# A change to a kernel

A Trainium2 kernel in Tile. Each change is traced through the code before it is run; then its result is given, and at the end why.

## The inputs

From the reference program:

~~~python
D_MODEL = 1024
BATCH = 1
SEQ = 1024
DEPTH = 2
CHUNK = 64
Q_BLOCK = 128
N_MIXERS = 2
ATTN_HEADS = 8
ATTN_HEAD_DIM = D_MODEL // (2 * ATTN_HEADS)
ATTN_V_DIM = 2 * ATTN_HEAD_DIM
ROPE_THETA = 10000.0
LAMBDA_STD = 0.1
D_RNN = D_MODEL
RG_BLOCK = 256
RG_HEADS = D_RNN // RG_BLOCK
CONV_WIDTH = 4
RG_C = 8.0
D_FF = 4 * D_MODEL
NORM_EPS = 1e-6
SUBLN_EPS = 1e-5
kernel_name = "hybrid_diffattn_rglru_streaming"
_first_inputs = setup_inputs
_narrow_inputs = setup_inputs
~~~

The reference program's inputs, by name, type and shape:

~~~text
x: float32 [1, 1024, 1024]
mix_norm_g: float32 [2, 1024]
mlp_norm_g: float32 [2, 1024]
attn_w_qkv: float32 [1, 1024, 3072]
attn_w_o: float32 [1, 1024, 1024]
attn_lq1: float32 [1, 64]
attn_lk1: float32 [1, 64]
attn_lq2: float32 [1, 64]
attn_lk2: float32 [1, 64]
attn_subln_g: float32 [1, 128]
rec_w_x: float32 [1, 1024, 1024]
rec_w_y: float32 [1, 1024, 1024]
rec_conv_w: float32 [1, 4, 1024]
rec_conv_b: float32 [1, 1024]
rec_w_a: float32 [1, 4, 256, 256]
rec_b_a: float32 [1, 1024]
rec_w_i: float32 [1, 4, 256, 256]
rec_b_i: float32 [1, 1024]
rec_lambda: float32 [1, 1024]
rec_w_o: float32 [1, 1024, 1024]
mlp_w1: float32 [2, 1024, 4096]
mlp_w2: float32 [2, 4096, 1024]
final_norm_g: float32 [1024]
~~~

## The kernel

This version passes the check below.

~~~python
import math
from contextlib import ExitStack
import numpy as np
import concourse.bass as bass
import concourse.tile as tile
from concourse import mybir
from concourse.masks import make_identity
F32 = mybir.dt.float32
F32R = mybir.dt.float32r
AF = mybir.ActivationFunctionType
ALU = mybir.AluOpType
AX = mybir.AxisListType
P = 128
D = 1024
S = 1024
NK = D // P
NT = S // P
H = 8
HD = 64
DFF = 4096
CH = 512
EPS = 1e-6
SUBLN_EPS = 1e-5
LAMBDA_INIT = 0.8 - 0.6 * math.exp(-0.3 * 0)
NEG = -3.0e38
def rope_tables():
    inv = np.float32(1.0) / np.power(10000.0, np.arange(0, HD, 2) / HD).astype(np.float32)
    ang = np.arange(S, dtype=np.float32)[:, None] * inv[None, :]
    cos = np.cos(ang.astype(np.float64)).astype(np.float32).T
    sin = np.sin(ang.astype(np.float64)).astype(np.float32).T
    c = np.concatenate([cos, cos, cos, cos], axis=0)
    s = np.concatenate([-sin, sin, -sin, sin], axis=0)
    return np.ascontiguousarray(c), np.ascontiguousarray(s)
class Trunk:
    def __init__(self, ctx, tc, ins, out):
        self.tc, self.nc, self.ins, self.out = tc, tc.nc, ins, out
        self.const = ctx.enter_context(tc.tile_pool(name="const", bufs=1))
        self.big = ctx.enter_context(tc.tile_pool(name="big", bufs=1))
        self.small = ctx.enter_context(tc.tile_pool(name="small", bufs=4))
        self.dram = ctx.enter_context(tc.tile_pool(name="dram", bufs=1, space=bass.MemoryType.DRAM))
        self.ps = ctx.enter_context(tc.tile_pool(name="ps", bufs=1, space=bass.MemoryType.PSUM))
        self.ps1 = ctx.enter_context(tc.tile_pool(name="ps1", bufs=2, space=bass.MemoryType.PSUM))
        self.n = 0
        self.turn = 0
        self.w_lo = None
    def t4(self, name, dt=F32, shape=(P, 1024), tag="T"):
        self.n += 1
        return self.big.tile(list(shape), dt, tag=tag, name=f"{name}_{self.n}", bufs=BUFS[tag])
    def raw(self, src, shape):
        t = self.t4("raw", F32, shape, "R")
        self.nc.sync.dma_start(out=t, in_=src)
        return t
    def sm(self, name, w, bufs=4):
        return self.small.tile([P, w], F32, tag=name, name=name, bufs=bufs)
    def acc2(self):
        self.n += 1
        return self.ps.tile([P, 1024], F32, tag="S", name=f"acc_{self.n}", bufs=2)
    def accg(self):
        self.n += 1
        return self.ps.tile([P, 512], F32, tag="G", name=f"acg_{self.n}", bufs=2)
    def acc1(self):
        self.n += 1
        return self.ps1.tile([P, 512], F32, tag="B", name=f"acb_{self.n}")
    def split(self, src, shape, name, tag="T", hi_eng=None, lo_eng=None):
        nc = self.nc
        hi = self.t4(name + "h", F32R, shape, tag)
        lo = self.t4(name + "l", F32R, shape, tag)
        if hi_eng is None:
            nc.scalar.activation(out=hi, in_=src, func=AF.Copy)
        else:
            hi_eng.tensor_copy(out=hi, in_=src)
        (lo_eng or nc.vector).tensor_tensor(out=lo, in0=src, in1=hi.bitcast(F32), op=ALU.subtract)
        return hi, lo
    def mm3(self, out, lh, ll, rh, rl, start, stop):
        mm = self.nc.tensor.matmul
        mm(out, lh, rh, start=start, stop=False)
        mm(out, lh, rl, start=False, stop=False)
        mm(out, ll, rh, start=False, stop=stop)
    def w_cols(self, w, c0):
        raw = self.raw(w[:, c0 : c0 + P].rearrange("(k p) m -> p k m", p=P), (P, NK, P))
        return self.split(raw, (P, NK, P), "w", "W", lo_eng=self.w_lo)
    def setup(self):
        nc, ins, c = self.nc, self.ins, self.const
        self.ident = c.tile([P, P], F32, name="ident")
        make_identity(nc, self.ident)
        self.ones = c.tile([P, 1], F32, name="ones")
        nc.vector.memset(self.ones, 1.0)
        self.mhalf = c.tile([P, NT], F32, name="mhalf")
        nc.vector.memset(self.mhalf, -0.5)
        warm = c.tile([P, 1], F32, name="warm")
        nc.scalar.activation(out=warm, in_=self.ones, func=AF.Square)
    def load_columns(self, names, part):
        nc, ins, c = self.nc, self.ins, self.const
        rows = self.t4("rows", F32, (P, P))
        at = 0
        for name in names:
            src = ins[name]
            src = src.rearrange("o a (k p) -> (o a k) p", p=P) if len(src.shape) == 3 else src.rearrange("a (k p) -> (a k) p", p=P)
            n = src.shape[0]
            nc.sync.dma_start(out=rows[at : at + n], in_=src)
            self.col[name] = (part, at)
            at += n
        ps = self.acc1()
        nc.tensor.transpose(ps[:, :at], rows[:at], self.ident[:at, :at])
        cols = c.tile([P, at], F32, name=f"cols{part}")
        nc.vector.tensor_copy(out=cols, in_=ps[:, :at])
        self.cols.append(cols)
    def vec(self, name, k, n=1):
        part, at = self.col[name]
        return self.cols[part][:, at + k : at + k + n]
    def lambda_full(self):
        nc, ins = self.nc, self.ins
        l4 = self.t4("l4", F32, (P, 4, HD))
        for i, n in enumerate(("attn_lq1", "attn_lk1", "attn_lq2", "attn_lk2")):
            nc.sync.dma_start(out=l4[:, i, :], in_=ins[n].to_broadcast([P, HD]))
        pr = self.t4("lpr", F32, (P, 2, HD))
        nc.vector.tensor_tensor(out=pr, in0=l4[:, 0::2, :], in1=l4[:, 1::2, :], op=ALU.mult)
        sm = self.sm("lsum", 2, 1)
        nc.vector.tensor_reduce(out=sm, in_=pr, axis=AX.X, op=ALU.add)
        base = self.sm("lbase", 2, 1)
        nc.vector.memset(base, math.e)
        ex = self.sm("lexp", 2, 1)
        nc.gpsimd.tensor_tensor(out=ex, in0=base, in1=sm, op=ALU.pow)
        self.neglam = self.const.tile([P, 1], F32, name="neglam")
        nc.vector.scalar_tensor_tensor(out=self.neglam, in0=ex[:, 1:2], scalar=LAMBDA_INIT, in1=ex[:, 0:1],
                                       op0=ALU.subtract, op1=ALU.subtract)
    def rsqrt_small(self, src, scale, eps, w):
        nc = self.nc
        ms = self.sm("ms", w)
        nc.vector.tensor_scalar(out=ms, in0=src, scalar1=scale, scalar2=eps, op0=ALU.mult, op1=ALU.add)
        r = self.sm("rstd", w)
        nc.gpsimd.tensor_tensor(out=r, in0=ms, in1=self.mhalf[:, :w], op=ALU.pow)
        return r
    def load_rows(self, t, tag):
        xt = self.t4("xt", tag=tag)
        self.nc.sync.dma_start(out=xt, in_=self.ins["x"][0][t * P : (t + 1) * P, :])
        return xt
    def turn_rows(self, t, xt):
        nc = self.nc
        ts = slice(t * P, (t + 1) * P)
        mid = self.t4("xm", F32, (P, 4, P))
        kept = self.t4("xk", F32, (P, NK, P))
        for half, ps in ((0, self.acc2()), (4, self.accg())):
            for k in range(4):
                nc.tensor.transpose(ps[:, k * P : (k + 1) * P], xt[:, (half + k) * P : (half + k + 1) * P], self.ident)
            for k in range(4):
                src, g = ps[:, k * P : (k + 1) * P], self.vec("mix_norm_g", half + k)
                hi, lo = self.xg[half + k][0][:, ts], self.xg[half + k][1][:, ts]
                if half == 0:
                    nc.vector.tensor_scalar(out=hi, in0=src, scalar1=g, scalar2=None, op0=ALU.mult)
                    nc.vector.scalar_tensor_tensor(out=lo, in0=src, scalar=g, in1=hi.bitcast(F32), op0=ALU.mult, op1=ALU.subtract)
                else:
                    m = mid[:, k, :]
                    nc.scalar.activation(out=m, in_=src, func=AF.Copy, scale=g)
                    nc.scalar.activation(out=hi, in_=m, func=AF.Copy)
                    nc.gpsimd.tensor_tensor(out=lo, in0=m, in1=hi.bitcast(F32), op=ALU.subtract)
            nc.vector.tensor_copy(out=kept[:, half : half + 4, :], in_=ps.rearrange("p (k c) -> p k c", c=P)[:, 0:4, :])
        nc.sync.dma_start(out=self.xT.rearrange("(k p) c -> p k c", p=P)[:, :, ts], in_=kept)
    def row_stats(self, t, xt):
        nc = self.nc
        sq = self.t4("xsq")
        nc.scalar.activation(out=sq, in_=xt, func=AF.Square, accum_out=self.ss[:, t : t + 1])
        ms = self.sm("ms", 1)
        nc.vector.tensor_scalar(out=ms, in0=self.ss[:, t : t + 1], scalar1=1.0 / D, scalar2=EPS, op0=ALU.mult, op1=ALU.add)
        nc.gpsimd.tensor_tensor(out=self.rs[:, t : t + 1], in0=ms, in1=self.mhalf[:, :1], op=ALU.pow)
    def scaled_split(self, src, col, hi, lo):
        nc = self.nc
        nc.scalar.activation(out=hi, in_=src, func=AF.Copy, scale=col)
        nc.vector.scalar_tensor_tensor(out=lo, in0=src, scalar=col, in1=hi.bitcast(F32), op0=ALU.mult, op1=ALU.subtract)
    def norm_begin(self):
        self.new_xg = [None] * NK
        self.ssacc = None
    def norm_block(self, k, x, gname, g0):
        nc = self.nc
        hi, lo = self.t4("xgh", F32R), self.t4("xgl", F32R)
        self.scaled_split(x, self.vec(gname, g0 + k), hi, lo)
        self.new_xg[k] = (hi, lo)
        if self.ssacc is None:
            self.ssacc = self.t4("ssacc")
            nc.scalar.activation(out=self.ssacc, in_=x, func=AF.Square)
        else:
            sq = self.t4("sq")
            nc.scalar.activation(out=sq, in_=x, func=AF.Square)
            nc.vector.tensor_tensor(out=self.ssacc, in0=self.ssacc, in1=sq, op=ALU.add)
    def parts_begin(self):
        self.sx, self.z = [None] * 4, [None] * NK
        self.xD = [self.dram.tile([P, S], F32, name=f"x{self.n}_{m}") for m in range(NK)]
        self.ssacc = None
    def parts_block(self, k, gname, g0):
        nc = self.nc
        x = self.x[k]
        nc.sync.dma_start(out=self.xD[k], in_=x)
        z = self.z[k] = self.t4("z")
        nc.scalar.activation(out=z, in_=x, func=AF.Copy, scale=self.vec(gname, g0 + k))
        if self.ssacc is None:
            self.ssacc = self.t4("ssacc")
            nc.scalar.activation(out=self.ssacc, in_=x, func=AF.Square)
        else:
            sq = self.t4("sq")
            nc.scalar.activation(out=sq, in_=x, func=AF.Square)
            nc.gpsimd.tensor_tensor(out=self.ssacc, in0=self.ssacc, in1=sq, op=ALU.add)
        i = k % 4
        b, d = self.z[i], self.z[i + 4]
        if b is None or d is None:
            return
        l, r = slice(0, CH), slice(CH, S)
        t12, t34 = self.t4("t12"), self.t4("t34")
        sub = lambda out, x, y: nc.vector.tensor_tensor(out=out, in0=x, in1=y, op=ALU.subtract)
        sub(t12[:, l], b[:, r], b[:, l])
        sub(t12[:, r], d[:, r], t12[:, l])
        sub(t34[:, l], d[:, r], b[:, r])
        sub(t34[:, r], t12[:, r], d[:, l])
        b11 = self.t4("b11", F32R, (P, 2, CH))
        nc.scalar.activation(out=b11[:, 0], in_=b[:, l], func=AF.Copy)
        nc.vector.tensor_tensor(out=b11[:, 1], in0=b[:, l], in1=b11[:, 0].bitcast(F32), op=ALU.subtract)
        h2, l2 = self.split(d, (P, S), "b2", lo_eng=nc.gpsimd)
        h12, l12 = self.split(t12, (P, S), "t12")
        h34, l34 = self.split(t34, (P, S), "t34")
        self.sx[i] = {"B11": (b11[:, 0], b11[:, 1]), "B21": (h2[:, l], l2[:, l]), "B22": (h2[:, r], l2[:, r]),
                      "T1": (h12[:, l], l12[:, l]), "T2": (h12[:, r], l12[:, r]),
                      "T3": (h34[:, l], l34[:, l]), "T4": (h34[:, r], l34[:, r])}
    def spread(self, r):
        nc = self.nc
        rb = self.t4("rstdb")
        for half in range(2):
            pb = self.acc1()
            for j in range(4):
                t = half * 4 + j
                nc.tensor.matmul(pb[:, j * P : (j + 1) * P], r[:, t : t + 1].to_broadcast([P, P]), self.ident,
                                 start=True, stop=True)
            nc.scalar.activation(out=rb[:, half * CH : (half + 1) * CH], in_=pb, func=AF.Copy)
        return rb
    def norm_later(self):
        nc = self.nc
        ssacc = self.ssacc
        got, cols = [], []
        def columns():
            ps = self.acc1()
            for j in range(NT):
                nc.tensor.matmul(ps[:, j : j + 1], ssacc[:, j * P : (j + 1) * P], self.ones, start=True, stop=True)
            cols.append(self.rsqrt_small(ps[:, :NT], 1.0 / D, EPS, NT))
        def get():
            if not got:
                if not cols:
                    columns()
                got.append(self.spread(cols[0]))
            return got[0]
        get.columns = columns
        return get
    def gemm_steps(self, w, xs, sel, evict, tag=None):
        wh, wl = w
        n = len(xs)
        mm = self.nc.tensor.matmul
        if tag is None:
            self.turn += 1
            tag = "SSG"[self.turn % 3]
        if tag == "S":
            groups = [(self.acc2(), slice(0, S))]
        else:
            groups = [(self.accg(), slice(half * CH, (half + 1) * CH)) for half in range(2)]
        for ps, span in groups:
            parts = [(slice(c - span.start, c - span.start + CH), slice(c, c + CH)) for c in range(span.start, span.stop, CH)]
            for k, (xh, xl) in enumerate(xs):
                a, b = wh[:, k, sel], wl[:, k, sel]
                for pc, cs in parts:
                    mm(ps[:, pc], a, xh[:, cs], start=(k == 0), stop=False)
                    mm(ps[:, pc], a, xl[:, cs], start=False, stop=False)
                for pc, cs in parts:
                    mm(ps[:, pc], b, xh[:, cs], start=False, stop=(k == n - 1))
                if k == n - 1:
                    evict(span, ps)
                yield len(parts)
    def gemm_block(self, w, xs, sel, evict):
        for _ in self.gemm_steps(w, xs, sel, evict):
            pass
    def proj_block(self, w, c0, evict):
        self.gemm_block(self.w_cols(w, c0), self.xg, slice(0, P), evict)
    def load_begin(self):
        nc = self.nc
        self.xg = [(self.t4("xgh", F32R), self.t4("xgl", F32R)) for _ in range(NK)]
        self.oT = [[self.dram.tile([P, S], F32, name=f"o{p}T{h}") for p in "hl"] for h in range(H - 1)]
        self.xT = self.dram.tile([D, S], F32, name="xT")
        self.ss = self.const.tile([P, NT], F32, name="ss0")
        self.rs = self.const.tile([P, NT], F32, name="rs0")
        self.v = []
    def v_weights(self, c):
        w = self.ins["attn_w_qkv"][0]
        return [self.raw(w[k2 * 256 : (k2 + 1) * 256, 2 * D + c * CH : 2 * D + (c + 1) * CH]
                         .rearrange("(k p) m -> p k m", p=P), (P, 2, CH)) for k2 in range(NK // 2)]
    def v_begin(self):
        nc = self.nc
        self.rows = [self.load_rows(0, "T")]
        raws = self.v_weights(0)
        self.rows.append(self.load_rows(1, "T"))
        parts = [self.split(raws[0], (P, 2, CH), "wv", lo_eng=nc.gpsimd)]
        self.turn_rows(0, self.rows[0])
        parts += [self.split(raw, (P, 2, CH), "wv") for raw in raws[1:]]
        self.turn_rows(1, self.rows[1])
        return parts
    def project_v(self, c, parts):
        nc = self.nc
        vt = [self.t4("v", F32, (P, 2, CH)) for _ in range(NT // 2)]
        rows = self.rows
        for t in range(NT):
            ts = slice(t * P, (t + 1) * P)
            ps = self.acc1()
            if c == 0 and t + 2 < NT:
                rows.append(self.load_rows(t + 2, "R"))
            for k in range(NK):
                wh, wl = parts[k // 2]
                xh, xl = self.xg[k]
                self.mm3(ps, xh[:, ts], xl[:, ts], wh[:, k % 2, :], wl[:, k % 2, :], k == 0, k == NK - 1)
            if c == 0:
                if t + 2 < NT:
                    self.turn_rows(t + 2, rows[t + 2])
                self.row_stats(t, rows[t])
            nc.scalar.activation(out=vt[t // 2][:, t % 2, :], in_=ps, func=AF.Copy, scale=self.rs[:, t : t + 1])
            if c and self.held:
                self.held.pop(0)()
        self.v.append(vt)
    def load_rope(self):
        nc = self.nc
        cos, sin = rope_tables()
        self.cos, self.sin = self.t4("cos"), self.t4("sin")
        nc.sync.dma_start(out=self.cos, in_=nc.inline_tensor(cos, name="rope_cos").ap())
        nc.sync.dma_start(out=self.sin, in_=nc.inline_tensor(sin, name="rope_sin").ap())
        rb = self.spread(self.rs)
        nc.vector.tensor_tensor(out=self.cos, in0=self.cos, in1=rb, op=ALU.mult)
        nc.gpsimd.tensor_tensor(out=self.sin, in0=self.sin, in1=rb, op=ALU.mult)
    def swap_halves(self, q):
        sw = self.t4("sw")
        for d in range(4):
            s = d ^ 1
            self.nc.sync.dma_start(out=sw[d * 32 : d * 32 + 32], in_=q[s * 32 : s * 32 + 32])
        return sw
    def rope(self, q, sw, then):
        nc = self.nc
        def add():
            nc.vector.tensor_tensor(out=q, in0=q, in1=sw, op=ALU.add)
            then()
        self.aside(RS, lambda: nc.vector.tensor_tensor(out=q, in0=q, in1=self.cos, op=ALU.mult))
        self.aside(RS, lambda: nc.vector.tensor_tensor(out=sw, in0=sw, in1=self.sin, op=ALU.mult))
        self.aside(RS, add)
    def parts_of(self, q, then):
        nc = self.nc
        h, l = self.t4("qkh", F32R), self.t4("qkl", F32R)
        nc.scalar.activation(out=h, in_=q, func=AF.Copy)
        def low():
            nc.vector.tensor_tensor(out=l, in0=q, in1=h.bitcast(F32), op=ALU.subtract)
            then(h, l)
        self.aside(RL, low)
    def stacked(self, name, first, second, c):
        t = self.t4(name, F32R)
        a, b = ROWS[c]
        self.nc.gpsimd.dma_start(out=t.bitcast(F32)[a], in_=first.bitcast(F32)[a])
        self.nc.gpsimd.dma_start(out=t.bitcast(F32)[b], in_=second.bitcast(F32)[a])
        return t
    def proj_steps(self, h, kind, w, tag):
        t = self.t4(kind)
        scale = HD ** -0.5 if kind == "q" else 1.0
        def evict(cs, ps):
            self.nc.scalar.activation(out=t[:, cs], in_=ps, func=AF.Copy, scale=scale)
        yield from self.gemm_steps(w, self.xg, slice(0, P), evict, tag)
        sw = self.swap_halves(t)
        def stack(hi, lo):
            if kind == "q":
                self.qk[h][0] = [self.stacked("qs", hi, lo, c) for c in range(2)]
            else:
                self.qk[h][1:] = [[self.stacked("ks", *p, c) for c in range(2)] for p in ((hi, lo), (lo, hi))]
        self.rope(t, sw, lambda: self.parts_of(t, stack))
    def scores(self, h, i):
        nc = self.nc
        n = (i + 1) * P
        qs, k1, k2 = self.qk[h]
        sums = self.sm("sums", 2)
        nmax = self.sm("nmax", 2)
        p = [self.t4("p"), self.t4("p")]
        cols = slice(i * P, (i + 1) * P)
        def products(c, out):
            for c0 in range(0, n, CH):
                c1 = min(n, c0 + CH)
                nc.tensor.matmul(out[:, c0:c1], qs[c][:, cols], k2[c][:, c0:c1], start=True, stop=False)
                nc.tensor.matmul(out[:, c0:c1], qs[c][:, cols], k1[c][:, c0:c1], start=False, stop=True)
        def exps(c, src):
            nc.scalar.activation(out=p[c][:, :n], in_=src, func=AF.Exp, bias=nmax[:, c : c + 1],
                                 accum_out=sums[:, c : c + 1])
        if n <= CH:
            ps = self.acc2().rearrange("p (c n) -> p c n", c=2)
            for c in range(2):
                products(c, ps[:, c, :])
            nc.vector.memset(ps[0:64, :, n - 64 : n], NEG)
            nc.vector.tensor_reduce(out=nmax, in_=ps[:, :, :n], axis=AX.X, op=ALU.max, negate=True)
            second = lambda: exps(1, ps[:, 1, :n])
            exps(0, ps[:, 0, :n])
        else:
            pss = []
            for c in range(2):
                ps = self.acc2()
                products(c, ps)
                nc.vector.memset(ps[0:64, n - 64 : n], NEG)
                nc.vector.tensor_reduce(out=nmax[:, c : c + 1], in_=ps[:, :n], axis=AX.X, op=ALU.max, negate=True)
                pss.append(ps)
            second = lambda: exps(1, pss[1][:, :n])
            exps(0, pss[0][:, :n])
        return p, sums, second
    def combine(self, i, p, sums):
        nc = self.nc
        n = (i + 1) * P
        r = self.sm("rsum", 2, 8)
        nc.vector.reciprocal(out=r, in_=sums)
        f = self.sm("fac", 1)
        nc.vector.scalar_tensor_tensor(out=f, in0=sums[:, 0:1], scalar=r[:, 1:2], in1=self.neglam, op0=ALU.mult, op1=ALU.mult)
        nc.vector.scalar_tensor_tensor(out=p[0][:, :n], in0=p[1][:, :n], scalar=f, in1=p[0][:, :n], op0=ALU.mult, op1=ALU.add)
        return p[0], r
    def keys_first(self, i, a):
        nc = self.nc
        aT = self.t4("aT")
        outs = []
        for j0 in range(0, i + 1, 4):
            j1 = min(i + 1, j0 + 4)
            ps = self.acc1()
            for j in range(j0, j1):
                nc.tensor.transpose(ps[:, (j - j0) * P : (j - j0 + 1) * P], a[:, j * P : (j + 1) * P], self.ident)
            outs.append((aT[:, j0 * P : j1 * P], ps[:, : (j1 - j0) * P]))
        return aT, outs
    def weighted(self, h, i, aT, r, o4, ss):
        nc = self.nc
        ps = self.acc1()
        v = self.v[h // 4]
        e = slice((h % 4) * P, (h % 4 + 1) * P)
        for j in range(i + 1):
            nc.tensor.matmul(ps[:, :P], aT[:, j * P : (j + 1) * P], v[j // 2][:, j % 2, e], start=(j == 0), stop=(j == i))
        nc.scalar.activation(out=o4[:, i % 4, :], in_=ps[:, :P], func=AF.Copy, scale=r[:, 0:1])
        sq = self.sm("osq", P, 2)
        nc.scalar.activation(out=sq, in_=o4[:, i % 4, :], func=AF.Square, accum_out=ss[:, i % 4 : i % 4 + 1])
    def subln(self, o4, ss, then):
        r = self.rsqrt_small(ss, 1.0 / P, SUBLN_EPS, 4)
        def scale():
            self.nc.vector.tensor_tensor(out=o4, in0=o4, in1=r[:, :, None].to_broadcast([P, 4, P]), op=ALU.mult)
            self.later(RT, then)
        self.aside(RN, scale)
    def turn_out(self, h, g, o4, o):
        nc = self.nc
        ps = self.acc1()
        for j in range(4):
            nc.tensor.transpose(ps[:, j * P : (j + 1) * P], o4[:, j, :], self.ident)
        cs = slice(g * CH, (g + 1) * CH)
        if o is not None:
            self.scaled_split(ps, self.g08, o[0][:, cs], o[1][:, cs])
        else:
            t, both = self.t4("ot", F32, (P, CH)), self.t4("ohl", F32R, (P, 2, CH))
            nc.scalar.activation(out=t, in_=ps, func=AF.Copy, scale=self.g08)
            nc.scalar.activation(out=both[:, 0, :], in_=t, func=AF.Copy)
            def parts():
                nc.vector.tensor_tensor(out=both[:, 1, :], in0=t, in1=both[:, 0, :].bitcast(F32), op=ALU.subtract)
                for p in range(2):
                    nc.sync.dma_start(out=self.oT[h][p][:, cs], in_=both[:, p, :].bitcast(F32))
            self.aside(R3, parts)
    def later(self, us, fn):
        if self.slot is None:
            fn()
            return
        s = self.slot
        while us > 0:
            us -= 2.8 + 0.65 * ORDER[s % NT]
            s += 1
        self.tasks.setdefault(s, []).append(fn)
    def aside(self, us, fn):
        if self.slot is None:
            self.held.append(fn)
            return
        s = self.slot
        while us > 0:
            us -= 2.8 + 0.65 * ORDER[s % NT]
            s += 1
        self.queue.append((s, fn))
    def run_aside(self, n):
        for at, fn in list(self.queue):
            if n and (at <= self.slot or self.slot >= H * NT):
                self.queue.remove((at, fn))
                fn()
                n -= 1
    def w_proj(self, h, kind):
        return self.w_cols(self.ins["attn_w_qkv"][0], (D if kind == "k" else 0) + h * P)
    def first_head(self):
        self.qk = [[None, None, None] for _ in range(H)]
        self.slot, self.held = None, []
        for kind in "qk":
            for _ in self.proj_steps(0, kind, self.w_proj(0, kind), "S"):
                pass
    def attention(self):
        nc = self.nc
        while self.held:
            self.held.pop(0)()
        self.queue = []
        o = [None] * H
        wo = self.ins["attn_w_o"][0]
        blocks = [(h, kind) for h in range(H) for kind in "qk"]
        def halves(h):
            parts = []
            for p in range(2):
                t = self.t4("o", F32R)
                nc.sync.dma_start(out=t.bitcast(F32), in_=self.oT[h][p])
                parts.append(t)
            return parts
        def ahead(steps, at, box, load):
            for n, step in enumerate(steps):
                if n == at:
                    box.append(load())
                yield step
        def fills():
            box = [self.w_proj(*blocks[2])]
            first = []
            for b in range(2, len(blocks)):
                load = (lambda: self.w_proj(*blocks[b + 1])) if b + 1 < len(blocks) else (lambda: self.w_out(wo, 0, 4, 0))
                if b in OLOAD:
                    first += [halves(h) for h in OLOAD[b]]
                yield from ahead(self.proj_steps(*blocks[b], box.pop(0), "G"), 5, box, load)
            self.x = []
            for m in range(NK):
                at = 3 if m % 2 == 1 and m < NK - 1 else -1
                wt = box[0] if m % 2 == 0 else box.pop(0)
                was = self.raw(self.xT[m * P : (m + 1) * P, :], (P, S))
                self.x.append(self.t4("x"))
                yield from ahead(self.out_block(first, wt, m, m % 2, False, None, "G"), at, box, lambda: self.w_out(wo, 0, 4, (m + 1) * P))
                y = self.x[m]
                self.aside(1, lambda y=y, was=was: nc.vector.tensor_tensor(out=y, in0=y, in1=was, op=ALU.add))
        fill = fills()
        done = 0
        def fill_to(n):
            nonlocal done
            while done < n:
                step = next(fill, None)
                if step is None:
                    break
                done += step
        rate = (FILL_TOTAL - FILL_LEAD - FILL_KEEP) / H
        self.slot, self.tasks = 0, {}
        fill_to(FILL_LEAD)
        work = {}
        LT, LW, LO = LAGS
        os = []
        s = -1
        with self.tc.manual_schedule(engines={EPE, EACT, EDVE, EPOOL}):
            while s + 1 < H * NT or work or self.tasks or self.queue:
                s += 1
                self.slot = s
                h, pos = divmod(s, NT)
                i = ORDER[pos]
                def run(part):
                    f = (sum(map(sum, FILL_PART[:pos])) + sum(FILL_PART[pos][:part])) / sum(map(sum, FILL_PART))
                    if h < H:
                        fill_to(FILL_LEAD + rate * (h + f))
                    else:
                        fill_to(FILL_TOTAL - FILL_KEEP + FILL_KEEP * (3 * pos + part) / (3 * LO))
                os += [halves(g) for g in LATE.get(s - (H - 1) * NT, ())]
                exp2 = None
                if h < H:
                    if pos == 0:
                        if h == H - 1:
                            o[h] = [self.t4("oh", F32R), self.t4("ol", F32R)]
                        o4 = [self.t4("o4", F32, (P, 4, P)) for _ in range(2)]
                        ss = [self.sm("oss", 4) for _ in range(2)]
                    p, sums, exp2 = self.scores(h, i)
                    work[s] = [h, i, p, sums, o4[i // 4], ss[i // 4]]
                run(1)
                if s - LT in work:
                    wk = work[s - LT]
                    wk[2], outs = self.keys_first(wk[1], wk[2])
                    for dst, src in outs:
                        nc.scalar.activation(out=dst, in_=src, func=AF.Copy)
                if exp2:
                    exp2()
                self.run_aside(ASIDE[0])
                for fn in self.tasks.pop(s, ()):
                    fn()
                assert s not in self.tasks
                run(2)
                if s - LW in work:
                    wk = work.pop(s - LW)
                    self.weighted(*wk)
                    if wk[1] % 4 == 3:
                        self.later(1, lambda wk=wk: self.subln(wk[4], wk[5], lambda: self.turn_out(wk[0], wk[1] // 4, wk[4], o[wk[0]])))
                run(3)
                if s in work:
                    wk = work[s]
                    wk[2], wk[3] = self.combine(wk[1], wk[2], wk[3])
                self.run_aside(ASIDE[1] if h < H else 4)
            for _ in fill:
                pass
            self.run_aside(len(self.queue))
            self.slot = None
        self.os = os + [halves(h) for h in range(4 + len(os), H - 1)] + [o[H - 1]]
        self.w_lo = None
    def w_out(self, w, r0, nb, c0):
        width = 1024 // nb
        raw = self.raw(w[r0 : r0 + nb * P, c0 : c0 + width].rearrange("(k p) m -> p k m", p=P), (P, nb, width))
        return self.split(raw, (P, nb, width), "wo", "W", lo_eng=self.w_lo)
    def out_block(self, blocks, wt, m, j, add=True, done=None, tag=None):
        nc = self.nc
        def evict(cs, ps):
            if add:
                nc.vector.tensor_tensor(out=self.x[m][:, cs], in0=self.x[m][:, cs], in1=ps, op=ALU.add)
            else:
                nc.scalar.activation(out=self.x[m][:, cs], in_=ps, func=AF.Copy)
        yield from self.gemm_steps(wt, blocks, slice(j * P, (j + 1) * P), evict, tag)
        if done is not None:
            done(m)
    def out_group(self, blocks, w, r0, done=None, order=tuple(range(NK)), first=None, beside=()):
        nb = len(blocks)
        per = NK // nb
        wt = {} if first is None else {order[0] // per: first}
        beside = iter(beside)
        for m in order:
            g = m // per
            if g not in wt:
                wt[g] = self.w_out(w, r0, nb, g * per * P)
            for _ in self.out_block(blocks, wt[g], m, m % per, done=done):
                pass
            next(beside, lambda: None)()
    def pair_weights(self, w1, i):
        nc = self.nc
        top, low = (self.raw(w1[:, c : c + P].rearrange("(k p) m -> p k m", p=P), (P, NK, P)) for c in (i * P, DFF // 2 + i * P))
        a, b = slice(0, 4), slice(4, 8)
        s12, s34 = self.t4("s12", F32, (P, NK, P)), self.t4("s34", F32, (P, NK, P))
        sub = lambda out, x, y, op=ALU.subtract: nc.vector.tensor_tensor(out=out, in0=x, in1=y, op=op)
        th, tl = self.split(top, (P, NK, P), "wt", "W" if i else "T", lo_eng=nc.gpsimd)
        sub(s12[:, a], low[:, a], low[:, b], ALU.add)
        sub(s12[:, b], s12[:, a], top[:, a])
        sub(s34[:, a], top[:, a], low[:, a])
        sub(s34[:, b], top[:, b], s12[:, b])
        lw = self.t4("wl", F32R, (P, 2, 4, P))
        nc.scalar.activation(out=lw[:, 0], in_=low[:, b], func=AF.Copy)
        nc.vector.tensor_tensor(out=lw[:, 1], in0=low[:, b], in1=lw[:, 0].bitcast(F32), op=ALU.subtract)
        h12, l12 = self.split(s12, (P, NK, P), "ws")
        h34, l34 = self.split(s34, (P, NK, P), "ws")
        return {"A11": (th[:, a], tl[:, a]), "A12": (th[:, b], tl[:, b]), "A22": (lw[:, 0], lw[:, 1]),
                "S1": (h12[:, a], l12[:, a]), "S2": (h12[:, b], l12[:, b]),
                "S3": (h34[:, a], l34[:, a]), "S4": (h34[:, b], l34[:, b])}
    def hidden_pair(self, w, i, rb, before):
        nc = self.nc
        mm = nc.tensor.matmul
        steps = (("A11", "B11"), ("A12", "B21"), ("S2", "T2"), ("S3", "T3"), ("S1", "T1"), ("S4", "B22"), ("A22", "T4"))
        p1, p2, p4 = self.acc1(), self.accg(), self.accg()
        p67, p53 = self.acc2(), self.acc2()
        l, r = slice(0, CH), slice(CH, S)
        banks = (p1, p2, p67[:, l], p67[:, r], p53[:, l], p53[:, r], p4)
        def product(n, k, first, last):
            a, b = steps[n]
            (ah, al), (bh, bl) = w[a], self.sx[k][b]
            mm(banks[n], ah[:, k], bh, start=first, stop=False)
            mm(banks[n], ah[:, k], bl, start=False, stop=False)
            mm(banks[n], al[:, k], bh, start=False, stop=last)
        def add(out, x, y, op=ALU.add):
            nc.vector.tensor_tensor(out=out, in0=x, in1=y, op=op)
        t = self.t4("mt")
        top, low = self.t4("ct"), self.t4("cl")
        u2, u3 = t[:, l], t[:, r]
        def done(n):
            if n == 0:
                nc.scalar.activation(out=u2, in_=p1, func=AF.Copy)
            elif n == 1:
                add(top[:, l], u2, p2)
            elif n == 2:
                add(u2, u2, banks[2])
            elif n == 3:
                add(u3, u2, banks[3])
            elif n == 4:
                add(top[:, r], u2, banks[4])
                add(low[:, r], u3, banks[4])
            elif n == 5:
                add(top[:, r], top[:, r], banks[5])
            else:
                add(low[:, l], u3, p4, ALU.subtract)
        for n in range(7):
            for k in range(4):
                product(n, k, k == 0, k == 3)
            done(n)
            if n in before:
                before[n]()
        def finish():
            for c in (top, low):
                nc.gpsimd.tensor_tensor(out=c, in0=c, in1=rb(), op=ALU.mult)
            for c, b in ((top, i), (low, i + 16)):
                nc.scalar.activation(out=c, in_=c, func=AF.Relu)
                nc.scalar.activation(out=c, in_=c, func=AF.Square)
                nc.sync.dma_start(out=self.hid[b], in_=c)
        return finish
    def hidden_load(self, hs, b):
        hs.append(self.split(self.raw(self.hid[b], (P, S)), (P, S), "h", lo_eng=self.nc.gpsimd if b % 2 else self.nc.vector))
    def mlp_first(self, layer):
        self.w = self.pair_weights(self.ins["mlp_w1"][layer], 0)
    def mlp(self, layer, done, last):
        nc = self.nc
        w1, w2 = self.ins["mlp_w1"][layer], self.ins["mlp_w2"][layer]
        rb = self.norm_later()
        self.hid = [self.dram.tile([P, S], F32, name=f"hid{layer}_{b}") for b in range(DFF // P)]
        hs = []
        for i in range(16):
            now = self.w
            if i + 1 < 16:
                self.w = self.pair_weights(w1, i + 1)
            else:
                for b in range(GROUPS[0][0], sum(GROUPS[0])):
                    self.hidden_load(hs, b)
                first = self.w_out(w2, GROUPS[0][0] * P, GROUPS[0][1], 0)
            before = {RB_AT[0]: rb.columns, RB_AT[1]: finish} if i == 1 else {}
            finish = self.hidden_pair(now, i, rb, before)
            if i:
                finish()
        self.x = []
        def load_x(n):
            for m in range(len(self.x), min(n, NK)):
                self.x.append(self.t4("x"))
                nc.sync.dma_start(out=self.x[m], in_=self.xD[m])
        load_x(2)
        for g, (b0, nb) in enumerate(GROUPS):
            now, hs = hs, []
            if g + 1 < len(GROUPS):
                nxt = [lambda b=b, hs=hs: self.hidden_load(hs, b) for b in range(GROUPS[g + 1][0], sum(GROUPS[g + 1]))]
                if g == 0:
                    nxt = [lambda m=m, f=f: (load_x(m + 3), f()) for m, f in enumerate(nxt)]
                self.out_group(now, w2, b0 * P, first=first, beside=nxt)
            elif last:
                self.final_group(now, w2, b0 * P)
            else:
                self.out_group(now, w2, b0 * P, done)
            first = None
    def final_group(self, hs, w, r0):
        nc = self.nc
        gb = self.raw(self.ins["final_norm_g"][None, :].to_broadcast([P, D]), (P, D))
        ws = []
        for f in range(4):
            raw = self.raw(w[r0 + f * P : r0 + (f + 1) * P, :], (P, D))
            ws.append(self.split(raw, (P, D), "w2"))
        def turned(t):
            a = self.t4("xn")
            for k0 in (0, 4):
                ps = self.accg()
                for k in range(4):
                    nc.tensor.transpose(ps[:, k * P : (k + 1) * P], self.x[k0 + k][:, t * P : (t + 1) * P], self.ident)
                nc.scalar.activation(out=a[:, k0 * P : (k0 + 4) * P], in_=ps, func=AF.Copy)
            return a
        xn = []
        for t in range(NT):
            ts = slice(t * P, (t + 1) * P)
            if t + 1 < NT:
                ps = self.acc2()
                parts = [(slice(c, c + CH), ps[:, c : c + CH]) for c in (0, CH)]
            else:
                parts = [(slice(a, b), bank()[:, : b - a]) for a, b, bank in zip(TAIL, TAIL[1:], (self.acc1, self.acc1, self.accg, self.accg))]
            for cs, ps in parts:
                for f in range(4):
                    self.mm3(ps, hs[f][0][:, ts], hs[f][1][:, ts], ws[f][0][:, cs], ws[f][1][:, cs], f == 0, f == 3)
            if t == 0:
                xn.append(turned(0))
            if t + 1 < NT:
                xn.append(turned(t + 1))
            y, sq = self.t4("fy"), self.t4("fsq")
            ss = self.sm("fss", len(parts))
            for c, (cs, ps) in enumerate(parts):
                nc.vector.tensor_tensor(out=xn[t][:, cs], in0=xn[t][:, cs], in1=ps, op=ALU.add)
                nc.scalar.activation(out=sq[:, cs], in_=xn[t][:, cs], func=AF.Square, accum_out=ss[:, c : c + 1])
                nc.vector.tensor_tensor(out=y[:, cs], in0=xn[t][:, cs], in1=gb[:, cs], op=ALU.mult)
            st = self.sm("fst", 1)
            nc.vector.tensor_reduce(out=st, in_=ss, axis=AX.X, op=ALU.add)
            r = self.rsqrt_small(st, 1.0 / D, EPS, 1)
            for c in range(2):
                cs = slice(c * CH, (c + 1) * CH)
                if c:
                    nc.scalar.activation(out=y[:, cs], in_=y[:, cs], func=AF.Copy, scale=r)
                else:
                    nc.vector.tensor_scalar(out=y[:, cs], in0=y[:, cs], scalar1=r, scalar2=None, op0=ALU.mult)
                (nc.sync if c == 0 else nc.scalar).dma_start(out=self.out[0, ts, cs], in_=y[:, cs])
    def rec_constants(self):
        nc = self.nc
        lam = self.vec("rec_lambda", 0, 8)
        neg = self.sm("rc_n", 8, 1)
        nc.vector.tensor_scalar(out=neg, in0=lam, scalar1=-1.0, scalar2=None, op0=ALU.mult)
        na = self.sm("rc_a", 8, 1)
        nc.vector.tensor_tensor(out=na, in0=lam, in1=neg, op=ALU.min)
        base = self.sm("rc_b", 8, 1)
        nc.vector.memset(base, math.e)
        e = self.sm("rc_e", 8, 1)
        nc.gpsimd.tensor_tensor(out=e, in0=base, in1=na, op=ALU.pow)
        d = self.sm("rc_d", 8, 1)
        nc.vector.tensor_scalar(out=d, in0=e, scalar1=2.0, scalar2=None, op0=ALU.add)
        nc.vector.reciprocal(out=d, in_=d)
        z = self.sm("rc_z", 8, 1)
        nc.vector.tensor_tensor(out=z, in0=e, in1=d, op=ALU.mult)
        z2 = self.sm("rc_z2", 8, 1)
        nc.vector.tensor_tensor(out=z2, in0=z, in1=z, op=ALU.mult)
        s = self.sm("rc_s", 8, 1)
        nc.vector.tensor_scalar(out=s, in0=z2, scalar1=1.0 / 21, scalar2=None, op0=ALU.mult)
        for m in range(19, 1, -2):
            nc.vector.scalar_tensor_tensor(out=s, in0=s, scalar=1.0 / m, in1=z2, op0=ALU.add, op1=ALU.mult)
        nc.vector.scalar_tensor_tensor(out=s, in0=s, scalar=1.0, in1=z, op0=ALU.add, op1=ALU.mult)
        mx = self.sm("rc_m", 8, 1)
        nc.vector.tensor_scalar(out=mx, in0=neg, scalar1=0.0, scalar2=4.0, op0=ALU.max, op1=ALU.mult)
        self.sp4 = self.const.tile([P, 8], F32, name="sp4")
        nc.vector.scalar_tensor_tensor(out=self.sp4, in0=s, scalar=8.0, in1=mx, op0=ALU.mult, op1=ALU.add)
        self.nsp8 = self.const.tile([P, 8], F32, name="nsp8")
        nc.vector.tensor_scalar(out=self.nsp8, in0=self.sp4, scalar1=-2.0, scalar2=None, op0=ALU.mult)
    def conv(self, wx, c, rb):
        nc = self.nc
        xp = self.t4("xp")
        def evict(cs, ps):
            nc.vector.tensor_tensor(out=xp[:, cs], in0=ps, in1=rb()[:, cs], op=ALU.mult)
        self.proj_block(wx, c * P, evict)
        xb = self.t4("xb")
        cw = lambda i: self.vec("rec_conv_w", i * 8 + c)
        nc.scalar.activation(out=xb, in_=xp, func=AF.Identity, scale=cw(3), bias=self.vec("rec_conv_b", c))
        for i in range(3):
            d = 3 - i
            nc.vector.scalar_tensor_tensor(out=xb[:, d:], in0=xp[:, : S - d], scalar=cw(i), in1=xb[:, d:],
                                           op0=ALU.mult, op1=ALU.add)
        return xb, self.split(xb, (P, S), "xb", lo_eng=nc.vector)
    def gelu2(self, wy, c, rb):
        nc = self.nc
        y = self.t4("y")
        def evict(cs, ps):
            nc.vector.tensor_tensor(out=y[:, cs], in0=ps, in1=rb()[:, cs], op=ALU.mult)
        self.proj_block(wy, c * P, evict)
        t = self.t4("gt")
        nc.scalar.activation(out=t, in_=y, func=AF.Square, scale=math.sqrt(0.044715))
        nc.vector.scalar_tensor_tensor(out=t, in0=t, scalar=1.0, in1=y, op0=ALU.add, op1=ALU.mult)
        nc.scalar.activation(out=t, in_=t, func=AF.Tanh, scale=math.sqrt(2.0 / math.pi))
        nc.vector.scalar_tensor_tensor(out=y, in0=t, scalar=1.0, in1=y, op0=ALU.add, op1=ALU.mult)
        return y
    def gate(self, w, g, xs, sel, name, b):
        nc = self.nc
        t = self.t4(name)
        def evict(cs, ps):
            nc.scalar.activation(out=t[:, cs], in_=ps, func=AF.Sigmoid, bias=b)
        self.gemm_block((w[0][:, g], w[1][:, g]), xs, sel, evict)
        return t
    def lru(self, r, ig, c, xb):
        nc = self.nc
        T = self.t4("T")
        nc.scalar.activation(out=T, in_=r, func=AF.Tanh, scale=self.sp4[:, c : c + 1])
        nc.scalar.activation(out=r, in_=r, func=AF.Exp, scale=self.nsp8[:, c : c + 1])
        nc.scalar.activation(out=r, in_=r, func=AF.Copy, scale=0.5, bias=0.5)
        w = self.t4("w")
        nc.vector.scalar_tensor_tensor(out=w, in0=T, scalar=1.0, in1=r, op0=ALU.add, op1=ALU.mult)
        nc.vector.scalar_tensor_tensor(out=w, in0=w, scalar=2.0, in1=r, op0=ALU.subtract, op1=ALU.mult)
        nc.scalar.activation(out=r, in_=T, func=AF.Sqrt, scale=4.0)
        nc.vector.scalar_tensor_tensor(out=T, in0=T, scalar=1.0, in1=w, op0=ALU.subtract, op1=ALU.mult)
        nc.vector.tensor_tensor(out=ig, in0=ig, in1=xb, op=ALU.mult)
        nc.vector.scalar_tensor_tensor(out=r, in0=r, scalar=-1.0, in1=w, op0=ALU.mult, op1=ALU.mult)
        nc.vector.tensor_tensor(out=r, in0=r, in1=ig, op=ALU.mult)
        nc.vector.tensor_tensor_scan(out=w, data0=T, data1=r, initial=0.0, op0=ALU.mult, op1=ALU.add)
        return w
    def recurrent(self, done):
        nc, ins = self.nc, self.ins
        wx, wy, wo = ins["rec_w_x"][0], ins["rec_w_y"][0], ins["rec_w_o"][0]
        self.xg = self.new_xg
        rb = self.norm_later()
        ys = []
        for n in range(4):
            rg = self.t4("raw", F32, (P, 2, 2, 256), "R")
            for gi, g in enumerate(("rec_w_a", "rec_w_i")):
                nc.sync.dma_start(out=rg[:, gi], in_=ins[g][0, n].rearrange("(k p) m -> p k m", p=P))
            wg = self.split(rg, (P, 2, 2, 256), "wg")
            xbs, xss, gates, parts, hs = [], [], [], [], []
            def lrus(at, n, only=None):
                for j in range(2) if only is None else (only,):
                    if LRU_AT[n][j] == at:
                        hs.append(self.lru(*parts[j]))
            for j in range(2):
                xb, xs = self.conv(wx, 2 * n + j, rb)
                xbs.append(xb)
                xss.append(xs)
            gates.append(self.gelu2(wy, 2 * n, rb))
            for j in range(2):
                c = 2 * n + j
                sel = slice(j * P, (j + 1) * P)
                r = self.gate(wg, 0, xss, sel, "r", self.vec("rec_b_a", c))
                ig = self.gate(wg, 1, xss, sel, "ig", self.vec("rec_b_i", c))
                parts.append((r, ig, c, xbs[j]))
                lrus("A", n, j)
            lrus("B", n)
            gates.append(self.gelu2(wy, 2 * n + 1, rb))
            lrus("C", n)
            for k, many in OUT_AT[n]:
                self.out_group(sum(ys[k : k + many], []), wo, k * 256)
            lrus("D", n)
            ys.append([])
            for j in range(2):
                nc.vector.scalar_tensor_tensor(out=hs[j], in0=gates[j], scalar=0.5, in1=hs[j], op0=ALU.mult, op1=ALU.mult)
                ys[n].append(self.split(hs[j], (P, S), "ys"))
        k, many = OUT_AT[4]
        self.out_group(sum(ys[k : k + many], []), wo, k * 256, done, beside=[lambda: self.mlp_first(1)])
        self.w_lo = None
    def run(self, ctx):
        nc, tc = self.nc, self.tc
        self.setup()
        self.col, self.cols = {}, []
        self.load_columns(("mix_norm_g",), 0)
        self.load_begin()
        self.project_v(0, self.v_begin())
        self.load_columns(("mlp_norm_g", "rec_conv_w", "rec_conv_b", "rec_b_a", "rec_b_i", "rec_lambda", "attn_subln_g"), 1)
        self.g08 = self.const.tile([P, 1], F32, name="g08")
        self.nc.vector.tensor_scalar(out=self.g08, in0=self.vec("attn_subln_g", 0), scalar1=1.0 - LAMBDA_INIT,
                                     scalar2=None, op0=ALU.mult)
        self.lambda_full()
        self.load_rope()
        parts = [self.split(raw, (P, 2, CH), "wv") for raw in self.v_weights(1)]
        self.first_head()
        self.project_v(1, parts)
        self.rec_constants()
        self.attention()
        wo = self.ins["attn_w_o"][0]
        self.parts_begin()
        self.mlp_first(0)
        self.out_group(self.os, wo, 512, lambda m: self.parts_block(m, "mlp_norm_g", 0), ORDER_A)
        def to_rec(m):
            if m == 0:
                self.norm_begin()
            self.norm_block(m, self.x[m], "mix_norm_g", 8)
        self.mlp(0, to_rec, False)
        def to_mlp(m):
            if m == 0:
                self.parts_begin()
            self.parts_block(m, "mlp_norm_g", 8)
        self.recurrent(to_mlp)
        self.mlp(1, None, True)
RS, RL, RN, RT, R3 = (10, 2, 3, 2, 3)
ASIDE = (1, 1)
LAGS = (1, 2, 4)
FILL_PART = [(1.24, 1.17, 0.33), (0.74, 1.39, 0.4), (0.52, 1.0, 0.14), (0.74, 1.26, 0.4), (0.74, 1.0, 0.56), (0.79, 0.94, 0.37), (0.89, 1.18, 0.4), (1.04, 1.23, 0.4)]
ORDER = (4, 5, 6, 7, 0, 1, 2, 3)
ROWS = ((slice(0, HD), slice(HD, P)), (slice(HD, P), slice(0, HD)))
EPE, EACT, EDVE, EPOOL = (getattr(mybir.EngineType, e) for e in ("PE", "Activation", "DVE", "Pool"))
FILL_TOTAL, FILL_LEAD, FILL_KEEP = (288, 30, 10)
OLOAD = {13: (0,), 14: (1, 2), 15: (3,)}
LRU_AT = ('BB', 'DD', 'AB', 'BB')
ORDER_A = (0, 1, 4, 5, 2, 3, 6, 7)
OUT_AT = ((), ((0, 1),), (), ((1, 1),), (2, 2))
LATE = {7: (4,)}
TAIL = (0, CH, 768, S)
RB_AT = (0, 2)
GROUPS = ((0, 4), (4, 8), (16, 8), (24, 8), (12, 4))
BUFS = {"R": 4, "W": 4, "T": 46}
_INS = ["x", "mix_norm_g", "mlp_norm_g", "attn_w_qkv", "attn_w_o", "attn_lq1", "attn_lk1", "attn_lq2", "attn_lk2",
        "attn_subln_g", "rec_w_x", "rec_w_y", "rec_conv_w", "rec_conv_b", "rec_w_a", "rec_b_a", "rec_w_i", "rec_b_i",
        "rec_lambda", "rec_w_o", "mlp_w1", "mlp_w2", "final_norm_g"]
def build(tc, ins, out):
    with ExitStack() as ctx:
        Trunk(ctx, tc, ins, out).run(ctx)
def kernel(**inputs):
    import concourse.bacc as bacc
    from concourse.bass_utils import run_bass_kernel_spmd
    nc = bacc.Bacc("TRN2", target_bir_lowering=False, num_devices=1, dynamic_dma_scratch_size=1024)
    arrays, ins = {}, {}
    for name in _INS:
        a = np.ascontiguousarray(inputs[name])
        arrays[f"in_{name}_dram"] = a
        ins[name] = nc.dram_tensor(f"in_{name}_dram", a.shape, mybir.dt.from_np(a.dtype), kind="ExternalInput").ap()
    out = nc.dram_tensor("out_dram", (1, S, D), F32, kind="ExternalOutput").ap()
    with tile.TileContext(nc, schedule_with_timeline_sim=True) as tc:
        build(tc, ins, out)
    r = run_bass_kernel_spmd(nc, [arrays], core_ids=[0])
    return r.results[0]["out_dram"]
~~~

## The check

Each version is built for the chip and then run in the instruction-level simulator with its race detector on. The run must end, and the outputs must be finite and agree with the reference within bounds. A version can fail by a data race, a semaphore race, a deadlock, NaN or inf, wrong values, a read of memory that it has not written, or a refusal by the build. The simulator fills memory that was never written with NaN and refuses most reads of bytes that still belong to an earlier tile. Tile gives a tile its slot at its first write; tiles of one tag take their slots in the order in which the code first writes them, while other ready work may be reordered; a deadlock over slots is found when the kernel is built.

## Change 1, to the kernel above

~~~diff
--- before.py
+++ after.py
@@ -414,7 +414,7 @@
         return p[0], r
     def keys_first(self, i, a):
         nc = self.nc
-        aT = self.t4("aT")
+        aT = self.t4("aT", tag="X")
         outs = []
         for j0 in range(0, i + 1, 4):
             j1 = min(i + 1, j0 + 4)
@@ -940,7 +940,7 @@
 TAIL = (0, CH, 768, S)
 RB_AT = (0, 2)
 GROUPS = ((0, 4), (4, 8), (16, 8), (24, 8), (12, 4))
-BUFS = {"R": 4, "W": 4, "T": 46}
+BUFS = {"R": 4, "W": 4, "X": 4, "T": 46}
 _INS = ["x", "mix_norm_g", "mlp_norm_g", "attn_w_qkv", "attn_w_o", "attn_lq1", "attn_lk1", "attn_lq2", "attn_lk2",
         "attn_subln_g", "rec_w_x", "rec_w_y", "rec_conv_w", "rec_conv_b", "rec_w_a", "rec_b_a", "rec_w_i", "rec_b_i",
         "rec_lambda", "rec_w_o", "mlp_w1", "mlp_w2", "final_norm_g"]
~~~

### Trace

1. The diff has two hunks.
   - In `keys_first`, `aT = self.t4("aT")` becomes `self.t4("aT", tag="X")`. The tile keeps shape (P, 1024) and dtype F32, and moves from pool tag "T" to a new tag "X" of pool `big`.
   - `BUFS` gains `"X": 4`. "R" and "W" stay at 4 and "T" stays at 46. No PSUM bank, semaphore or index changes.

2. Does the new tag resolve? `t4` runs `self.big.tile(list(shape), dt, tag=tag, name=..., bufs=BUFS[tag])`. `BUFS["X"]` is 4, so the lookup succeeds. `BUFS` is a module constant that is set before `build` runs. This closes.

3. Are the operands legal and written before they are read? `keys_first` returns `outs` with destinations `aT[:, j0 * P : j1 * P]` for j0 = 0 and, when i >= 4, j0 = 4.
   - For i = 0 the single copy covers columns 0:128. For i = 3 it covers 0:512. For i = 7 two copies cover 0:512 and 512:1024.
   - `nc.scalar.activation(out=dst, in_=src, func=AF.Copy)` writes them from PSUM into SBUF.
   - `weighted` reads `aT[:, j * P : (j + 1) * P]` for j in 0..i, exactly the written columns, under the same tile object through `wk[2]`. This closes.

4. Do four slots suffice in time? `LAGS = (1, 2, 4)` gives LT = 1 and LW = 2.
   - At s = 1, `keys_first` makes the aT of block 0. At s = 2 it makes that of block 1, and the copies are issued before `work.pop(s - LW)` sends block 0 to `weighted`.
   - At a middle trip s = 30, the tile of block 29 is written, then block 28 is consumed. At s = 64 the last tile (block 63) is written, and at s = 65 it is consumed.
   - At most two aT tiles are live, against four slots. The fifth first write waits for a release whose reader was issued trips earlier. No slot cycle arises from X.

5. Does tag "T" lose anything? Its sequence only drops the aT tiles and its 46 slots remain, so every T tile has at least the room it had before. Releases of other T tiles do not depend on aT keeping a T slot. No new wait cycle shows here.

6. Does the SBUF still hold the pools? The growth is four slots, so the total is added in bytes per partition.
   - An R slot is 4096 bytes at most, as with (P, 1024) F32, (P, NK, P) or (P, 2, 2, 256). R: 4 × 4096 = 16384.
   - A W slot, such as (P, 8, 128) F32R or (P, 4, 256), is 4096 bytes. W: 16384.
   - The largest T tile is (P, 1024) at 4 bytes, 4096. T: 46 × 4096 = 188416.
   - `big` before: 16384 + 16384 + 188416 = 221184.
   - X: (P, 1024) F32, 4 × 4096 = 16384. `big` after: 237568.

7. What is the limit? The Trainium skill's SBUF page gives 224 KiB active per partition on trn2, which is 229376 bytes, with the descriptor scratch taken out of that. Here `dynamic_dma_scratch_size=1024`, so at most 228352 bytes are left if the scratch is just that.
   - Before: 221184 leaves 7168 bytes for `const` and `small`. `ident` takes 512, `osq` takes 2 × 512 = 1024, and the remaining tiles are columns of a few to a few hundred bytes. That agrees with a passing build.
   - After: 237568 exceeds 229376 by 8192 bytes, even with `const`, `small` and the scratch counted as zero.

8. Could X share bytes with T, R or W? Tiles of one tag share that tag's `bufs` slots, and a different tag has its own. `big` is entered once through `ctx.enter_context` in `__init__` and lives until the end of `build`, so all four tags are held together. Nothing lowers "T" from 46 to 42 to pay for X. The 16384 bytes are purely additional.

9. Weighing: the data flow, slot lifetimes and operand legality of the moved tile all close (steps 3 to 5). The space sum fails on every schedule, by at least 8192 bytes per partition, and it is met during the build, before the simulator runs. The forecast is that the build refuses the kernel for lack of SBUF space.

Verdict before the run: the build refuses it (chance of passing: 2 in 100).

### Result

The version was refused by the build.

~~~text
ValueError: Not enough space for pool "big" with 232 kb per partition, max_allocated=0 in MemoryType.SB. There was 221.65625 kb per partition left
  Pool allocated at kernel.py:38
  line 961, in kernel: build(tc, ins, out)
  line 948, in build: with ExitStack() as ctx:
~~~

## Trying a fix

Steps 6 to 8 found this fault. Their sum of 237568 bytes is the message's 232 kb for pool "big"; the 221.65625 kb left by then is 226976 bytes. The new "X": 4 adds its 16 kb to an unchanged "T": 46. The two counts must together stay at 46, and T's live tiles must fit the remainder.

~~~diff
--- before.py
+++ after.py
@@ -936,10 +936,10 @@
 LRU_AT = ('BB', 'DD', 'AB', 'BB')
 ORDER_A = (0, 1, 4, 5, 2, 3, 6, 7)
-OUT_AT = ((), ((0, 1),), (), ((1, 1),), (2, 2))
+OUT_AT = ((), ((0, 1),), ((1, 1),), (), (2, 2))
 LATE = {7: (4,)}
 TAIL = (0, CH, 768, S)
 RB_AT = (0, 2)
 GROUPS = ((0, 4), (4, 8), (16, 8), (24, 8), (12, 4))
-BUFS = {"R": 4, "W": 4, "X": 4, "T": 46}
+BUFS = {"R": 4, "W": 4, "X": 2, "T": 44}
 _INS = ["x", "mix_norm_g", "mlp_norm_g", "attn_w_qkv", "attn_w_o", "attn_lq1", "attn_lk1", "attn_lq2", "attn_lk2",
         "attn_subln_g", "rec_w_x", "rec_w_y", "rec_conv_w", "rec_conv_b", "rec_w_a", "rec_b_a", "rec_w_i", "rec_b_i",
~~~

The pool returns to 216 kb. Two X slots hold the two live aT tiles. With 44 T slots, recurrent at n = 3 would need up to 46 while ys[1] and ys[2] wait; emitting ys[1] at n = 2 frees four and keeps the order of sums. The pair loop of mlp needs about 43. The attention loop is the open risk: its projections, o halves and p tiles fill T almost completely, so a slot deadlock there remains possible. Chance of passing: 64 in 100.

The patched version deadlocked.

~~~text
DeadlockException: Deadlock detected!
Tile raw_758_4675 (needed by I-4676, InstDMACopy from kernel.py::51) is waiting for a slot of tag 'R' of pool 'big' (bufs=4); all of that tag's slots are held by raw_682_4242, raw_708_4387, raw_734_4549, raw_744_4596.
Tile ks_662_4129 (needed by I-4130, InstDMACopy from kernel.py::355) is waiting for a slot of tag 'T' of pool 'big' (bufs=44); all of that tag's slots are held by cos_95_723, ks_565_3605, ks_566_3608, ks_567_3611, ks_568_3614, ks_659_4120, ks_660_4123, ks_661_4126, o4_595_3760, o_574_3647, o_575_3649, o_616_3874, o_617_3876, o_618_3878, o_619_3880, p_654_4101, q_620_3882, qkh_651_4070, qkl_652_4071, qs_537_3427, qs_538_3430, qs_631_3942, qs_632_3945, sin_96_724, v_124_890, v_125_891, v_126_892, v_127_893, xgh_11_97, xgh_13_99, xgh_15_101, xgh_17_103, xgh_3_89, xgh_5_91, xgh_7_93, xgh_9_95, xgl [cut]
[cut]
~~~

### A second try, on top of the first

The build now grants the space, so the first cause was right, but its T count fell short in attention. ks_662 waits for T while 44 slots are held. The printed names are six ks, one more ks (seven in all), four qs, qkh, qkl, q_620, p_654, one o4, six o, four v, cos and sin; the cut part is likely the rest of the sixteen xgh and xgl. The seven ks fit keys of heads 5 and 6 while stacked copies qkh and qkl, so 45 are needed. The o tiles come from OLOAD keys 13 and 14, long before out_block reads first. The R wait for raw_758 likely follows from it. A repair must free a T slot there without shrinking X below its two live tiles. Loading all o halves after the last projection frees six, since the xg slots are then released.

~~~diff
--- before.py
+++ after.py
@@ -514,7 +514,6 @@
             for b in range(2, len(blocks)):
                 load = (lambda: self.w_proj(*blocks[b + 1])) if b + 1 < len(blocks) else (lambda: self.w_out(wo, 0, 4, 0))
-                if b in OLOAD:
-                    first += [halves(h) for h in OLOAD[b]]
                 yield from ahead(self.proj_steps(*blocks[b], box.pop(0), "G"), 5, box, load)
+            first += [halves(h) for h in OLOAD]
             self.x = []
             for m in range(NK):
@@ -933,5 +932,5 @@
 EPE, EACT, EDVE, EPOOL = (getattr(mybir.EngineType, e) for e in ("PE", "Activation", "DVE", "Pool"))
 FILL_TOTAL, FILL_LEAD, FILL_KEEP = (288, 30, 10)
-OLOAD = {13: (0,), 14: (1, 2), 15: (3,)}
+OLOAD = (0, 1, 2, 3)
 LRU_AT = ('BB', 'DD', 'AB', 'BB')
 ORDER_A = (0, 1, 4, 5, 2, 3, 6, 7)
~~~

The reported point drops from 45 T tiles to 39. The eight o tiles are loaded in head 6, when all projections are past and sixteen xg slots come free; heads 0 to 3 have written their oT by then, and out_block still gets the same list. Pool bytes do not change. What may remain is another tight point hidden by this one: the mlp pair loop at about 43, or the recurrent phase at n = 3. Chance of passing: 77 in 100.

The patched version passed the check.

The run confirms that 2 X and 44 T slots fit and that the slot deadlock is gone; the patched version was not run on a chip. The patch cures both faults and keeps `aT` under its own tag. It gives up two of the requested X slots, two T slots, and the loading of `o` halves during projections. The second try inferred the cut names: the message prints 36 whole names, all eight xgh among them, and the eight xgl tiles would make 44. No run tested the `OUT_AT` hunk alone, so its need is unproven.

## Why change 1 failed

Two rules decide the runs. The first comes from the first message: a pool must fit in what is left of a partition. `t4` asks for `bufs=BUFS[tag]` slots, each tag has its own, and before the change T's 46 slots also served `aT`.

The second comes from the deadlock. The tiles that must live together under one tag may not outnumber its slots, when their last uses come later than a first write that still waits. Moving `aT` to X takes its tiles out of T, but T lost two slots for good. The printed names hold a single `p`, which fits `combine` having run while ks_662 still waited. By then `weighted` has already released one `aT`, so the shared 46 slots could lend that slot to another tile. Two fixed X slots cannot. Delaying the `o` halves until `self.xg` has had its last reader lowers the number of T tiles that must live together.

The trace in hindsight. The forecast was right, and by the real cause: steps 6 to 8 decided it and hold. The result settles the doubt whether X adds its own slots beside T, and replaces the upper bound of 228352 bytes with the real remainder, 226976. Steps 4 and 5 were not run for four X slots beside 46 T slots, since no program was built. The later runs bear on them only in part: the patched version passes with two X slots, which agrees with the two live tiles of step 4. With T at 44 the first try deadlocked, so step 5's room for T rests on its 46 slots, which the space does not allow beside X.

To carry over. When a tile moves to a new tag in a pool that nearly fills the partition, add slots times slot bytes over every tag that some tile uses, and check whether the old tag's count was lowered to pay for it. If it was, count the old tag's live tiles again at its tightest points, since split slots can no longer be lent from one kind of tile to the other.
